# A change to a kernel

A Trainium2 kernel in raw Bass. Each change is traced through the code before it is run; then its result is given, and at the end why.

## The inputs

From the reference program:

~~~python
D_MODEL = 1024
BATCH = 1
SEQ = 512
DEPTH = 1
DEC_BATCH = 8
DEC_SEQ = 4
PAST_LEN = 4096
PAGE_SIZE = 128
MLSTM_WIDTH = D_MODEL // 2
MLSTM_HEADS = 4
MLSTM_DK = MLSTM_WIDTH // MLSTM_HEADS
MLSTM_DV = MLSTM_WIDTH // MLSTM_HEADS
CONV_WIDTH = D_MODEL - MLSTM_WIDTH
CONV_KERNEL = 31
CONV_GROUPS = 8
MIX_WIDTH = MLSTM_WIDTH + CONV_WIDTH
CHUNK = 64
IN_COLS = 4 * MLSTM_WIDTH + 2 * MLSTM_HEADS + 2 * CONV_WIDTH
PEER_HEADS = 8
N_KEYS = 128
N_EXPERTS = N_KEYS * N_KEYS
PEER_TOPK = 16
PEER_KEY_DIM = 256
PEER_HALF = PEER_KEY_DIM // 2
PEER_BLOCK = 256
EPS = 1e-6
kernel_name = 'hymba_mlstm_conformer_peer_step'
_drawn_inputs = setup_inputs
def setup_inputs(seed: int = 0) -> dict:
    key = jax.random.key(seed)
    ks = jax.random.split(key, 24)
    f32 = jnp.float32
    nrm = lambda k, s: jax.random.normal(k, s, dtype=f32)
    x_prompt = nrm(ks[0], (BATCH, SEQ, D_MODEL))
    x_sample = nrm(ks[1], (DEC_BATCH, DEC_SEQ, D_MODEL))
    state_C = 0.1 * nrm(ks[2], (DEPTH, DEC_BATCH, MLSTM_HEADS, MLSTM_DK, MLSTM_DV))
    state_n = 0.5 * nrm(ks[3], (DEPTH, DEC_BATCH, MLSTM_HEADS, MLSTM_DK))
    state_m = nrm(ks[4], (DEPTH, DEC_BATCH, MLSTM_HEADS))
    state_conv = 0.5 * nrm(ks[5], (DEPTH, DEC_BATCH, CONV_KERNEL - 1, CONV_WIDTH))
    norm_mix = 1.0 + 0.02 * nrm(ks[6], (DEPTH, D_MODEL))
    w_in = nrm(ks[7], (DEPTH, D_MODEL, IN_COLS)) * D_MODEL ** -0.5
    b_i = 0.1 * nrm(ks[8], (DEPTH, MLSTM_HEADS))
    b_f = 3.0 + 0.5 * nrm(ks[9], (DEPTH, MLSTM_HEADS))
    b_gates = jnp.concatenate([b_i, b_f], axis=-1)
    w_dw = nrm(ks[10], (DEPTH, CONV_KERNEL, CONV_WIDTH)) * CONV_KERNEL ** -0.5
    b_dw = 0.02 * nrm(ks[11], (DEPTH, CONV_WIDTH))
    gn_gain = 1.0 + 0.02 * nrm(ks[12], (DEPTH, CONV_WIDTH))
    gn_bias = 0.02 * nrm(ks[13], (DEPTH, CONV_WIDTH))
    w_out = nrm(ks[14], (DEPTH, MIX_WIDTH, D_MODEL)) * MIX_WIDTH ** -0.5
    norm_ffn = 1.0 + 0.02 * nrm(ks[15], (DEPTH, D_MODEL))
    w_query = nrm(ks[16], (DEPTH, D_MODEL, PEER_HEADS * PEER_KEY_DIM)) * D_MODEL ** -0.5
    keys1 = nrm(ks[17], (DEPTH, PEER_HEADS, N_KEYS, PEER_HALF)) * PEER_HALF ** -0.5
    keys2 = nrm(ks[18], (DEPTH, PEER_HEADS, N_KEYS, PEER_HALF)) * PEER_HALF ** -0.5
    u_experts = nrm(ks[19], (DEPTH, N_EXPERTS, D_MODEL)) * D_MODEL ** -0.5
    v_experts = 0.1 * nrm(ks[20], (DEPTH, N_EXPERTS, D_MODEL))
    norm_final = 1.0 + 0.02 * nrm(ks[21], (D_MODEL,))
    return {'x_prompt': x_prompt, 'x_sample': x_sample,
            'state_C': state_C, 'state_n': state_n, 'state_m': state_m, 'state_conv': state_conv,
            'norm_mix': norm_mix, 'w_in': w_in, 'b_gates': b_gates, 'w_dw': w_dw, 'b_dw': b_dw,
            'gn_gain': gn_gain, 'gn_bias': gn_bias, 'w_out': w_out, 'norm_ffn': norm_ffn,
            'w_query': w_query, 'keys1': keys1, 'keys2': keys2, 'u_experts': u_experts,
            'v_experts': v_experts, 'norm_final': norm_final}
def setup_inputs(seed=0):
    import zlib
    import numpy as np
    out = dict(_drawn_inputs(seed))
    spreads = {}
    factors = {'b_dw': 3.539, 'gn_gain': 5.921, 'gn_bias': 7.27, 'norm_ffn': 8.0, 'norm_final': 2.741}
    for name, (base, spread) in spreads.items():
        noise = np.random.default_rng([zlib.crc32(name.encode()), seed]).standard_normal(out[name].shape)
        drawn = base * np.exp(spread * noise) if base else spread * noise
        out[name] = __import__('jax').numpy.asarray(drawn.astype(out[name].dtype))
    for name, factor in factors.items():
        out[name] = (out[name] * factor).astype(out[name].dtype)
    return out
~~~

## The kernel

This version passes the check below. Parts that the changes do not touch are left out, as marked.

~~~python
import concourse.bass as bass
from concourse import mybir
from contextlib import ExitStack
D = 1024
KC = D // 128
SEQ, NB, NT = 512, 8, 4
NS = NB * NT
H = 4
CC = 4
TAPS = 31
HIST = TAPS - 1
QC = 16
PH = 8
TOPK = 16
PICKS = PH * TOPK
# ... lines 16 to 21 left out
TILES = [(NS, 0, 0), (128, NS, 0), (128, 0, 1), (128, 128, 1), (128, 256, 1)]
GROUPS = [(0, 1), (2, 3, 4)]
WIDTH = [NS + 128, 384]
GMAX = 384
XN_SLOT = [0, 1, 2, 3, 0]
N_IN, N_OUT = 24, 8
N_W = N_IN + N_OUT + QC
W_SLOTS = 4
KINDS_IN = [("g", c) if h == 0 else ("a", c) for c in range(CC) for h in range(2)] + \
           [("o", c) for c in range(H)] + [("k", c) for c in range(H)] + \
           [("q", c) for c in range(H)] + [("v", c) for c in range(H)]
U_SLOTS, V_SLOTS = 8, 4
N_PICK = [PICKS * NS // 128] + [PICKS] * 4
FIRST_PICK = [sum(N_PICK[:t]) for t in range(5)]
BLOCK = 8
def pp_jobs():
    jobs = []
    for g, tiles in enumerate(GROUPS):
        jobs += [("xT", t, half) for t in tiles for half in range(2)]
        jobs += [("gate_i", g), ("gate_f", g)]
        jobs += [("in", g, i) for i in range(N_IN)]
        jobs += [("mean", g, c) for c in range(CC)] + [("var", g, c) for c in range(CC)]
# ... lines 44 to 46 left out
        jobs += [("x2T", t, half) for t in tiles for half in range(2)]
        for c in range(QC):
            jobs += [("query", g, c), ("score", g, c)]
    return {name: n for n, name in enumerate(jobs)}
class Steps:
# ... lines 52 to 56 left out
    def done(self, but=0):
        if self.n - but > 0:
            self.engine.wait_ge(self.sem, self.n - but)
def build(nc, a, o):
    f32, u32 = mybir.dt.float32, mybir.dt.uint32
    ALU, ACT, AX = mybir.AluOpType, mybir.ActivationFunctionType, mybir.AxisListType
    ds = bass.ds
    J = pp_jobs()
    with ExitStack() as ctx:
        def sb(name, shape, dt=f32):
            return ctx.enter_context(nc.sbuf_tensor(name, shape, dt))
# ... lines 68 to 74 left out
            if len(dims) == 1:
                return flat
            names = " ".join(dims)
            return flat.rearrange(f"p ({names}) -> p {names}", **dims)
        W = sb("w_ring", [128, W_SLOTS, KC, 128])
        x = sb("x_res", [128, 5, D])
# ... lines 81 to 86 stand in the diff
        region = sb("region", [128, 3 * QC * 128])
        qT = view(region, 0, h=H, n=GMAX)
        kT = view(region, H * GMAX, h=H, n=GMAX)
        cv = view(region, 2 * H * GMAX, c=CC, n=GMAX)
        ct = view(region, 3 * H * GMAX, c=CC, n=GMAX)
        score = view(region, 0, t=3, c=QC, k=128)
        qry = mixT[:, 0:2, :]
        u_ring = sb("u_ring", [128, U_SLOTS * D])
        v_ring = sb("v_ring", [128, V_SLOTS * D])
        U = [u_ring[:, s * D:(s + 1) * D] for s in range(U_SLOTS)]
        V = [v_ring[:, s * D:(s + 1) * D] for s in range(V_SLOTS)]
        Cs = view(u_ring, 0, h=H, b=NB, e=128)
        us = view(v_ring, 0, c=CC, b=NB, w=HIST + NT)
# ... lines 100 to 102 left out
        keys = sb("keys_T", [128, QC, 128])
# ... lines 104 to 111 left out
        topv = view(scratch, 0, c=QC, k=TOPK)
        topi = view(scratch, 256, c=QC, k=TOPK)
        topf = view(scratch, 512, c=QC, k=TOPK)
        cand = view(scratch, 768, h=PH, c=CAND)
        ceid = view(scratch, 1168, h=PH, c=CAND)
        best = view(scratch, 1568, h=PH, k=TOPK)
        pos = view(scratch, 1696, h=PH, k=TOPK)
# ... lines 119 to 125 stand in the diff
        idxS = sb("expert_idx_spread", [128, N_PICK[0]], u32)
        subS = sb("score_spread", [128, N_PICK[0]])
        u_idx = sb("u_idx_now", [128, 2, BLOCK], u32)
        v_idx = sb("v_idx_now", [128, 2, BLOCK], u32)
        diag = sb("diag", [128, V_SLOTS, 128])
        ident = sb("ident", [128, 128])
# ... lines 132 to 148 left out
        wdw = sb("w_dw", [128, CC, TAPS])
        bdw = sb("b_dw", [128, CC])
        gng = sb("gn_gain", [128, CC])
        gnb = sb("gn_bias", [128, CC])
# ... lines 153 to 163 left out
        rstd = sb("rstd", [128, 3, 5])
        zsum = sb("z_sum", [128, PH])
# ... lines 166 to 178 left out
        sumsq1, rstd1, xs_ready = sem("sumsq1"), sem("rstd1"), sem("xs_ready")
        neg_f, log_f = sem("neg_f"), sem("log_f")
        u_ready, centred, squared, normed = sem("u_ready"), sem("centred"), sem("squared"), sem("normed")
        mix_c, conv_done, hist_ready = sem("mix_c"), sem("conv_done"), sem("hist_ready")
# ... lines 183 to 189 left out
        spread_x, spread_i = sem("spread_x"), sem("spread_i")
        scores_read, picked = sem("scores_read"), sem("picked")
        u_land = [sem(f"u_land{s}") for s in range(U_SLOTS)]
        v_land = [sem(f"v_land{s}") for s in range(V_SLOTS)]
        u_free, v_done, diag_ready = sem("u_free"), sem("v_done"), sem("diag_ready")
        staged = sem("staged")
# ... lines 196 to 202 left out
        def evacuated(eng, job):
            eng.wait_ge(pp_free[J[job] % 2], J[job] // 2 + 1)
# ... lines 205 to 215 left out
        def _(sp):
            def load_x(t):
                rows = TILES[t][0]
                src = a["x_sample"] if t == 0 else a["x_prompt"][(t - 1) * 128:t * 128, :]
                sp.dma_start(x[0:rows, t, :], src).then_inc(ld_x[t], 16)
# ... lines 221 to 232 left out
            for dst, name in ((wdw[:, :, :], "w_dw"), (bdw[:, :], "b_dw"), (gng[:, :], "gn_gain"),
                              (gnb[:, :], "gn_bias"), (m0[:, :], "state_m"), (nsm[:, :, :], "state_n"),
                              (us[:, :, :, 0:HIST], "conv_hist")):
                sp.dma_start(dst, a[name]).then_inc(ld_small, 16)
# ... lines 237 to 250 left out
            for s in range(1, 4):
                sp.dma_start(xn[NS * s:NS * (s + 1), 0, :], xn[0:NS, 0, :]).then_inc(spread_x, 16)
            sp.wait_ge(picked, 1)
            for s in range(4):
                part = slice(N_PICK[0] * s, N_PICK[0] * (s + 1))
                sp.dma_start(idxS[NS * s:NS * (s + 1), :], idx[0:NS, 0, part]).then_inc(spread_i, 16)
                sp.dma_start(subS[NS * s:NS * (s + 1), :], sub[0:NS, 0, part]).then_inc(spread_i, 16)
# ... lines 258 to 267 left out
            for t in range(5):
                sp.wait_ge(y_ready, t + 1)
                dst = o["y_s"] if t == 0 else o["y_p"][(t - 1) * 128:t * 128, :]
                sp.dma_start(dst, x[0:TILES[t][0], t, :]).then_inc(out_y, 16)
# ... lines 272 to 275 left out
        def _(pool):
# ... lines 277 to 286 left out
            const(pool.affine_select(out=ident[:, :], in_=ident[:, :], compare_op=ALU.not_equal, fill=1.0,
                                     base=0, pattern=[[-1, 128]], channel_multiplier=1))
            step(pool.affine_select(out=negS[:, :], in_=negS[:, :], compare_op=ALU.is_ge, fill=NEG,
                                    base=0, pattern=[[-4, NB], [0, NT]], channel_multiplier=1))
            step(pool.affine_select(out=bmask[:, :], in_=bmask[:, :], compare_op=ALU.is_ge, fill=0.0,
                                    base=0, pattern=[[-4, NB]], channel_multiplier=1))
            step(pool.iota(iota_i[:, :], [[1, CAND]], base=0, channel_multiplier=0))
            const(pool.affine_select(out=negP[:, :], in_=negP[:, :], compare_op=ALU.is_ge, fill=NEG,
                                     base=0, pattern=[[1, 128]], channel_multiplier=-1))
            const(pool.affine_select(out=sel[:, :, :], in_=sel[:, :, :], compare_op=ALU.not_equal, fill=1.0,
                                     base=0, pattern=[[-1, H], [0, 128]], channel_multiplier=1))
            for at, base, mul in ((0, 63, -1), (64, -64, 1)):
                const(pool.affine_select(out=halves[:, at:at + 64], in_=halves[:, at:at + 64], compare_op=ALU.is_ge,
                                         fill=0.0, base=base, pattern=[[0, 64]], channel_multiplier=mul))
# ... lines 301 to 312 left out
            const(pool.affine_select(out=negS[:, :], in_=negS[:, :], compare_op=ALU.is_ge, fill=NEG,
                                     base=0, pattern=[[4, NB], [1, NT]], channel_multiplier=-1))
            const(pool.affine_select(out=bmask[:, :], in_=bmask[:, :], compare_op=ALU.is_ge, fill=0.0,
                                     base=NT - 1, pattern=[[4, NB]], channel_multiplier=-1))
            const(pool.tensor_copy(iota[:, :], iota_i[:, :]))
            for s in range(4):
                ins = pool.affine_select(out=fold[:, :], in_=fold[:, :], compare_op=ALU.not_equal, fill=1.0,
                                         base=-NS * s, pattern=[[-1, NS]], channel_multiplier=1)
                if s < 3:
                    step(ins)
                    step.done()
                else:
                    const(ins)
# ... lines 326 to 355 stand in the diff
                n = J[name]
                if n >= 2:
                    pe.wait_ge(pp_free[n % 2], n // 2)
                return pp[n % 2]
            def transposes(name, src, rows, cols_of, count):
                p = job(name)
                for i in range(count):
                    ins = pe.transpose(p[:, i * 128:i * 128 + rows], cols_of(src, i), ident[0:rows, 0:rows])
                ins.then_inc(pp_full, 1)
# ... lines 365 to 367 left out
            def project(name, g, n, actT, rows_out):
                w = weights(n)
                p = job(name)
                if rows_out:
                    parts = [(i, TILES[t][0], TILES[t][1]) for i, t in enumerate(GROUPS[g])]
                else:
                    parts = [(0, 128, 0)]
                for i, rows, col in parts:
# ... lines 376 to 380 left out
                            ins = pe.matmul(p[:, 0:WIDTH[g]], w[:, k, :], actT[:, k, 0:WIDTH[g]],
                                            start=(k == 0), stop=(k == KC - 1))
                ins.then_inc(pp_full, 1)
            def inputs(g):
                for t in GROUPS[g]:
# ... lines 386 to 394 stand in the diff
                if g == 0:
                    pe.wait_ge(ld_small, 16 * 11)
                for kind, at in (("gate_i", 0), ("gate_f", H)):
                    p = job((kind, g))
                    for k in range(KC):
# ... lines 400 to 402 left out
                for i, (kind, _) in enumerate(KINDS_IN):
                    project(("in", g, i), g, g * N_W + i, xnT, kind in "ov")
            def conv_stats(g):
                n = WIDTH[g]
                pe.wait_ge(conv_done, g + 1)
                for c in range(CC):
                    p = job(("mean", g, c))
                    pe.matmul(p[:, 0:n], halves[:, :], cv[:, c, 0:n], start=True, stop=True).then_inc(pp_full, 1)
                for c in range(CC):
                    pe.wait_ge(squared, CC * g + c + 1)
                    p = job(("var", g, c))
                    pe.matmul(p[:, 0:n], halves[:, :], ct[:, c, 0:n], start=True, stop=True).then_inc(pp_full, 1)
            def attention(t):
                rows, col, g = TILES[t]
# ... lines 417 to 422 left out
                for kind, k in enumerate((1, 3, 4, 5)):
                    pe.transpose(pS[0:rows, 4 * kind:4 * kind + 4], R[:, k, 0:rows], ident[0:4, 0:4])
# ... lines 425 to 486 left out
            def outputs(g):
                pe.wait_ge(mix_c, CC * (g + 1))
# ... lines 489 to 492 left out
            def queries(g):
# ... lines 494 to 500 left out
                for t in GROUPS[g]:
                    for half in range(2):
                        evacuated(pe, ("x2T", t, half))
                if g == 0:
                    pe.wait_ge(ld_keys, 16)
                for c in range(QC):
                    project(("query", g, c), g, g * N_W + N_IN + N_OUT + c, xnT, False)
                    p = job(("score", g, c))
                    evacuated(pe, ("query", g, c))
                    for i, t in enumerate(GROUPS[g]):
                        rows, col, _ = TILES[t]
# ... lines 512 to 514 left out
            def experts(t):
                rows, _, g = TILES[t]
                if t:
                    pe.wait_ge(y_ready, t)
                for half in range(2):
                    pe.matmul(yps[0:rows, half * 512:(half + 1) * 512], ident[0:rows, 0:rows],
                              x[0:rows, t, half * 512:(half + 1) * 512], start=True, stop=True, skip_group_check=True)
                first = FIRST_PICK[t]
                with pe.Fori(0, N_PICK[t] // BLOCK) as i:
                    for r in range(BLOCK):
                        s = r % V_SLOTS
                        pe.wait_ge(v_land[s], i * (16 * BLOCK // V_SLOTS) + 16 * (first // V_SLOTS + r // V_SLOTS + 1))
                        pe.wait_ge(diag_ready, i * BLOCK + (first + r + 1))
                        for half in range(2):
                            ins = pe.matmul(yps[0:rows, half * 512:(half + 1) * 512], diag[:, s, 0:rows],
                                            V[s][:, half * 512:(half + 1) * 512], start=False, stop=True,
                                            skip_group_check=True)
                        ins.then_inc(v_done, 1)
            pe.wait_ge(consts, N_CONST)
            inputs(0)
            evacuated(pe, ("in", 0, N_IN - 1))
            evacuated(pe, ("in", 0, N_IN - 2))
# ... lines 537 to 543 left out
            evacuated(pe, ("in", 1, N_IN - 1))
            evacuated(pe, ("in", 1, N_IN - 2))
# ... lines 546 to 553 left out
        def _(act):
            step = Steps(act, s_act)
            A = act.activation
            def norm1(g):
                for t in GROUPS[g]:
                    rows = TILES[t][0]
                    act.wait_ge(ld_x[t], 16)
                    step.done()
                    step(A(xn[0:rows, XN_SLOT[t] if g == 0 else 2, :], x[0:rows, t, :], ACT.Square, accum_out=ss[0:rows, 0, t:t + 1]))
                step.done()
                lo, hi = GROUPS[g][0], GROUPS[g][-1] + 1
                A(ss[:, 0, lo:hi], ss[:, 0, lo:hi], ACT.Sqrt, bias=eps[:, :], scale=1.0 / D).then_inc(sumsq1, 1)
            def scale_x(g):
# ... lines 567 to 575 stand in the diff
                filled(act, job)
                if gain:
                    for i in range(4):
                        k = 4 * half + i
                        ins = A(xnT[:, k, col:col + rows], bank(job)[:, i * 128:i * 128 + rows], ACT.Copy, scale=gmix[:, k:k + 1])
                else:
                    ins = A(xnT[:, 4 * half:4 * half + 4, col:col + rows],
                            bank(job)[:, :].rearrange("p (i n) -> p i n", i=4)[:, :, 0:rows], ACT.Copy)
                ins.then_inc(free(job), 1)
            def inputs(g):
# ... lines 586 to 588 left out
                    act.wait_ge(ld_small, 16 * 11)
                for t in GROUPS[g]:
                    for half in range(2):
                        spread_T("xT", t, half, True)
                for at, (kind, bias) in enumerate((("gate_i", bi), ("gate_f", bf))):
                    job = (kind, g)
# ... lines 595 to 603 stand in the diff
                    if kind == "g":
                        ins = A(ct[:, c, 0:n], p[:, 0:n], ACT.Sigmoid)
                    elif kind == "a" and g == 0:
                        step(A(us[:, c, :, HIST:], p[:, 0:NS].rearrange("p (b t) -> p b t", t=NT), ACT.Copy))
                        ins = A(up[:, c, HIST:HIST + 128], p[:, NS:n], ACT.Copy)
                    elif kind == "a":
                        ins = A(up[:, c, HIST:HIST + n], p[:, 0:n], ACT.Copy)
                    elif kind == "k":
                        ins = A(kT[:, c, 0:n], p[:, 0:n], ACT.Copy, scale=128 ** -0.5)
                    elif kind == "q":
                        ins = A(qT[:, c, 0:n], p[:, 0:n], ACT.Copy)
                    else:
                        dst, f = (v, ACT.Copy) if kind == "v" else (sigo, ACT.Sigmoid)
                        if g == 0:
                            step(A(dst[0:NS, 0, c, :], p[0:NS, 0:128], f))
                            ins = A(dst[:, 1, c, :], p[:, 128:256], f)
                        else:
                            ins = A(dst[:, 0:3, c, :], p[:, 0:384].rearrange("p (t e) -> p t e", t=3), f)
# ... lines 622 to 624 left out
            def mixer(g):
                n = WIDTH[g]
                act.wait_ge(neg_f, g + 1)
                step(A(lf[:, 0:n], lf[:, 0:n], ACT.Exp))
                step.done()
                A(lf[:, 0:n], lf[:, 0:n], ACT.Ln, bias=1.0).then_inc(log_f, 1)
                for c in range(CC):
                    act.wait_ge(centred, CC * g + c + 1)
                    A(ct[:, c, 0:n], cv[:, c, 0:n], ACT.Square).then_inc(squared, 1)
                for c in range(CC):
                    job = ("var", g, c)
                    filled(act, job)
                    A(ct[:, c, 0:n], bank(job)[:, 0:n], ACT.Sqrt, bias=eps[:, :]).then_inc(free(job), 1)
                for c in range(CC):
                    act.wait_ge(normed, CC * g + c + 1)
                    A(mixT[:, CC + c, 0:n], cv[:, c, 0:n], ACT.Silu, bias=gnb[:, c:c + 1], scale=gng[:, c:c + 1]).then_inc(mix_c, 1)
                for t in GROUPS[g]:
                    rows, col, _ = TILES[t]
                    nb = NB if t == 0 else 1
                    act.wait_ge(rows_set, t + 1)
                    step(A(R[:, 3:6, 0:rows], R[:, 3:6, 0:rows], ACT.Exp))
                    A(decR[:, 0:nb], decR[:, 0:nb], ACT.Exp).then_inc(rows_exp, 1)
                    if t == 0:
                        act.wait_ge(att_b, 1)
                        A(BT, pB[:, 0:H * NS].rearrange("p (h n) -> p h n", h=H), ACT.Copy).then_inc(bt_copied, 1)
                    act.wait_ge(att_e, t + 1)
                    for h in range(H):
                        ins = A(att[0:rows, h, 0:rows], att[0:rows, h, 0:rows], ACT.Exp, bias=cols[0:rows, 0, h:h + 1])
# ... lines 653 to 655 left out
                    A(mixT[:, 0:H, col:col + rows], bank(job)[:, :].rearrange("p (h n) -> p h n", h=H)[:, :, 0:rows],
                      ACT.Copy).then_inc(free(job), 1)
                for t in GROUPS[g]:
                    rows = TILES[t][0]
                    evacuated(act, ("out", g, N_OUT - 1))
                    evacuated(act, ("out", g, N_OUT - 2))
                    if t == 4:
                        act.wait_ge(u_free, U_SLOTS + N_PICK[0])
                    step(A(xn[0:rows, XN_SLOT[t], :], x[0:rows, t, :], ACT.Square, accum_out=ss[0:rows, 1, t:t + 1]))
                    step.done()
                    A(ss[0:rows, 1, t:t + 1], ss[0:rows, 1, t:t + 1], ACT.Sqrt, bias=eps[0:rows, :], scale=1.0 / D).then_inc(sumsq2, 1)
            def queries(g):
                n = WIDTH[g]
                for t in GROUPS[g]:
                    for half in range(2):
                        spread_T("x2T", t, half, False)
                for c in range(QC):
                    job = ("query", g, c)
                    filled(act, job)
                    A(qry[:, c % 2, 0:n], bank(job)[:, 0:n], ACT.Copy).then_inc(free(job), 1)
                    job = ("score", g, c)
                    filled(act, job)
                    if g == 0:
                        step(A(score[0:NS, 0, c, :], bank(job)[0:NS, 0:128], ACT.Copy))
                        ins = A(score[:, 1, c, :], bank(job)[:, 128:256], ACT.Copy)
                    else:
                        ins = A(score[:, 0:3, c, :], bank(job)[:, 0:384].rearrange("p (t k) -> p t k", t=3), ACT.Copy)
                    ins.then_inc(free(job), 1)
            def gates(t):
                n = N_PICK[t]
                s = subS[:, :] if t == 0 else sub[:, t % 2, :]
                act.wait_ge(u_free, U_SLOTS + FIRST_PICK[t] + n)
                if t == 0:
                    act.wait_ge(spread_i, 16 * 8)
                step(A(s, s, ACT.Exp))
                A(dots[:, t % 2, 0:n], dots[:, t % 2, 0:n], ACT.Gelu).then_inc(z_act, 1)
            def diagonals(t):
                src = fold if t == 0 else ident
                w = NS if t == 0 else 128
                first = FIRST_PICK[t]
                act.wait_ge(z_ready, t + 1)
                with act.Fori(0, N_PICK[t] // BLOCK) as i:
                    for r in range(BLOCK):
                        act.wait_ge(v_done, i * BLOCK + (first + r + 1))
                        A(diag[:, r % V_SLOTS, 0:w], src[:, 0:w], ACT.Copy,
                          scale=z[:, t % 2, ds(i * BLOCK + r, 1)]).then_inc(diag_ready, 1)
            def final(t):
                rows = TILES[t][0]
                act.wait_ge(v_done, V_SLOTS + FIRST_PICK[t] + N_PICK[t])
                step(A(x[0:rows, t, :], yps[0:rows, :], ACT.Square, accum_out=ss[0:rows, 2, t:t + 1]))
                step.done()
                A(ss[0:rows, 2, t:t + 1], ss[0:rows, 2, t:t + 1], ACT.Sqrt, bias=eps[0:rows, :], scale=1.0 / D).then_inc(sumsq3, 1)
            act.wait_ge(consts, N_CONST)
            norm1(0)
            inputs(0)
            mixer(0)
            queries(0)
            inputs(1)
            gates(0)
            diagonals(0)
# ... lines 716 to 737 stand in the diff
                                win = src[:, c, :, j:j + NT]
                                out = out.rearrange("p (b t) -> p b t", t=NT)
                            else:
                                win = src[:, c, j:j + span.stop - span.start]
# ... lines 742 to 752 stand in the diff
                dve.reciprocal(rstd[:, 0, lo:hi], ss[:, 0, lo:hi]).then_inc(rstd1, 1)
            def mixer_first(g):
                n = WIDTH[g]
                evacuated(dve, ("gate_f", g))
                evacuated(dve, ("gate_i", g))
                dve.scalar_tensor_tensor(out=lf[:, 0:n], in0=rowsIF[:, 1, 0:n], scalar=-1.0, in1=rowsIF[:, 1, 0:n],
                                         op0=ALU.mult, op1=ALU.min).then_inc(neg_f, 1)
                last = ("in", g, 2 * CC - 1)
                evacuated(dve, last)
                evacuated(dve, ("in", g, 2 * CC - 2))
                if g == 0:
                    step(dve.tensor_tensor(us[:, :, :, HIST:], us[:, :, :, HIST:],
                                           ct[:, :, 0:NS].rearrange("p c (b t) -> p c b t", t=NT), ALU.mult))
                    dve.tensor_tensor(up[:, :, HIST:HIST + 128], up[:, :, HIST:HIST + 128], ct[:, :, NS:n],
                                      ALU.mult).then_inc(u_ready, 1)
                else:
                    dve.tensor_tensor(up[:, :, HIST:HIST + n], up[:, :, HIST:HIST + n], ct[:, :, 0:n],
# ... lines 770 to 776 stand in the diff
                step.done()
                if g == 0:
                    root1(1)
                    dve.tensor_copy(up[:, :, 0:HIST], up[:, :, 128:128 + HIST]).then_inc(hist_ready, 1)
                for c in range(CC):
# ... lines 782 to 785 left out
                    dve.nop(nofuse=True).then_inc(centred, 1)
                    dve.nop(nofuse=True).then_inc(free(job), 1)
                for c in range(CC):
                    evacuated(dve, ("var", g, c))
# ... lines 790 to 792 left out
            def rows_of(t):
                rows, col, g = TILES[t]
# ... lines 795 to 803 left out
                if sample:
                    step(dve.tensor_copy(gx, gg))
                    step.done()
                    first = bt(gx)[:, :, 0:1]
                    step(dve.tensor_tensor(first, first, m0[:, :].unsqueeze(2), ALU.max))
# ... lines 809 to 831 left out
            def attention(t):
                rows, col, g = TILES[t]
# ... lines 834 to 836 left out
                if t >= 1:
                    evacuated(dve, ("hT", t - 1))
# ... lines 839 to 884 left out
                if t == 0:
# ... lines 886 to 905 left out
                    dve.nop(nofuse=True).then_inc(att_done, 1)
                else:
# ... lines 908 to 915 left out
                    dve.nop(nofuse=True).then_inc(att_done, 1)
# ... lines 917 to 927 left out
            def norm2(t):
                rows = TILES[t][0]
                dve.wait_ge(sumsq2, t + 1)
                step(dve.reciprocal(rstd[0:rows, 1, t:t + 1], ss[0:rows, 1, t:t + 1]))
                step.done()
                if t == 0:
# ... lines 934 to 961 stand in the diff
                step(dve.tensor_single_scalar(first[:, :, 0, :], first[:, :, 0, :], 128.0, ALU.mult))
                step.done()
                for out, src in ((cand, vals), (ceid, first)):
                    for i, ni, nj, at in PAIRS:
                        shape = [rows, PH, ni, nj]
                        dst = out[0:rows, :, at:at + ni * nj]
                        if ni == 1:
                            step(dve.tensor_tensor(dst, src[:, :, 0, i:i + 1].broadcast_to([rows, PH, nj]), src[:, :, 1, 0:nj], ALU.add))
                        elif nj == 1:
                            step(dve.tensor_tensor(dst, src[:, :, 0, i:i + ni], src[:, :, 1, 0:1].broadcast_to([rows, PH, ni]), ALU.add))
                        else:
                            step(dve.tensor_tensor(dst.rearrange("p h (i j) -> p h i j", i=ni),
                                                   src[:, :, 0, i:i + ni].unsqueeze(3).broadcast_to(shape),
                                                   src[:, :, 1, 0:nj].unsqueeze(2).broadcast_to(shape), ALU.add))
                step.done()
                posu = pos[0:rows].bitcast(u32)
                for half in range(2):
                    k = slice(8 * half, 8 * half + 8)
                    for h in range(PH):
                        step(dve.max(best[0:rows, h, k], cand[0:rows, h, :]))
                    step.done()
                    for h in range(PH):
                        step(dve.max_index(posu[:, h, k], best[0:rows, h, k], cand[0:rows, h, :]))
                    if half == 0:
                        step.done()
                        for h in range(PH):
                            step(dve.match_replace(cand[0:rows, h, :], best[0:rows, h, k], cand[0:rows, h, :], LOW))
                        step.done()
                step.done()
                step(dve.tensor_copy(posf[0:rows], posu))
# ... lines 992 to 998 stand in the diff
                        step(dve.scalar_tensor_tensor(out=hit[0:rows, k % HITS, :], in0=iota[0:rows, :], scalar=posf[0:rows, h, k:k + 1],
# ... lines 1000 to 1007 stand in the diff
                    dve.wait_ge(spread_x, 48)
                    dve.wait_ge(xn_ready, 1)
                with dve.Fori(lo, hi) as i:
                    for r in range(BLOCK):
                        dve.wait_ge(u_land[r], i * 16 + 16 * (first // BLOCK + 1))
                        dve.scalar_tensor_tensor(out=U[r], in0=U[r], scalar=1.0, in1=xn[:, XN_SLOT[t], :],
                                                 op0=ALU.mult, op1=ALU.mult,
                                                 accum_out=dots[:, t % 2, ds(i * BLOCK + r, 1)]).then_inc(u_free, 1)
            def gates(t):
                n = N_PICK[t]
                nh = n // TOPK
                s = (subS[:, :] if t == 0 else sub[:, t % 2, :]).rearrange("p (h k) -> p h k", k=TOPK)
                zt = z[:, t % 2, 0:n]
                dve.wait_ge(z_act, t + 1)
                if t >= 2:
                    dve.wait_ge(diag_ready, FIRST_PICK[t - 1])
                step(dve.tensor_reduce(zsum[:, 0:nh], s, AX.X, ALU.add))
                step.done()
                step(dve.reciprocal(zsum[:, 0:nh], zsum[:, 0:nh]))
                step.done()
                step(dve.tensor_tensor(zt.rearrange("p (h k) -> p h k", k=TOPK), s, bc(zsum[:, 0:nh], 2, [128, nh, TOPK]), ALU.mult))
                step.done()
                dve.tensor_tensor(zt, zt, dots[:, t % 2, 0:n], ALU.mult).then_inc(z_ready, 1)
            def final(t):
                rows = TILES[t][0]
# ... lines 1033 to 1035 left out
                step(dve.reciprocal(rstd[0:rows, 2, t:t + 1], ss[0:rows, 2, t:t + 1]))
                step.done()
                dve.scalar_tensor_tensor(out=x[0:rows, t, :], in0=yps[0:rows, :], scalar=rstd[0:rows, 2, t:t + 1],
                                         in1=gain[0:rows, :], op0=ALU.mult, op1=ALU.mult).then_inc(y_ready, 1)
            dve.wait_ge(consts, N_CONST)
            dve.memset(credit[:, 0:1], 0.0).then_inc(u_free, U_SLOTS)
            dve.memset(credit[:, 1:2], 0.0).then_inc(v_done, V_SLOTS)
            root1(0)
            dve.wait_ge(ld_small, 16 * 11)
            mixer_first(0)
            for t in GROUPS[0]:
                rows_of(t)
                attention(t)
            for j in range(N_OUT):
# ... lines 1050 to 1082 stand in the diff
    import numpy as np
    import concourse.bacc as bacc
    from concourse.bass_utils import run_bass_kernel_spmd
    def chunks(w):
        k, n = w.shape
        return w.reshape(k // 128, 128, n // 128, 128).transpose(2, 1, 0, 3)
    w = H * 128
    wi = w_in[0]
    part = {"q": wi[:, 0:w], "k": wi[:, w:2 * w], "v": wi[:, 2 * w:3 * w], "o": wi[:, 3 * w:4 * w],
            "a": wi[:, 4 * w + 2 * H:4 * w + 2 * H + w], "g": wi[:, 4 * w + 2 * H + w:]}
    part = {name: chunks(p) for name, p in part.items()}
    w_all = np.concatenate([np.stack([part[kind][c] for kind, c in KINDS_IN]), chunks(w_out[0]), chunks(w_query[0])])
    chan = lambda p: p.reshape(CC, 128).T
    ins = {
# ... lines 1097 to 1101 left out
        "w_dw": w_dw[0].reshape(TAPS, CC, 128).transpose(2, 1, 0),
        "b_dw": chan(b_dw[0]), "gn_gain": chan(gn_gain[0]), "gn_bias": chan(gn_bias[0]),
        "state_C": state_C[0].transpose(2, 1, 0, 3), "state_n": state_n[0].transpose(2, 1, 0), "state_m": state_m[0].T,
        "conv_hist": state_conv[0].reshape(NB, HIST, CC, 128).transpose(3, 2, 0, 1),
        "keys_T": np.stack([keys1[0], keys2[0]], axis=1).reshape(QC, 128, 128).transpose(2, 0, 1),
        "norm_ffn": norm_ffn[0:1], "norm_final": norm_final.reshape(1, D),
        "u_experts": u_experts[0], "v_experts": v_experts[0],
    }
    outs = {"y_p": (SEQ, D), "y_s": (NS, D), "C_p": (128, H, 128), "n_p": (128, H), "m_p": (H, 1),
            "conv_p": (128, CC, HIST), "C_s": (128, H, NB, 128), "n_s": (128, H, NB), "m_s": (H, NB),
            "conv_s": (128, CC, NB, HIST)}
    nc = bacc.Bacc("TRN2", target_bir_lowering=False, num_devices=1)
    ins = {name: np.ascontiguousarray(p) for name, p in ins.items()}
    a = {name: nc.dram_tensor(f"in_{name}", p.shape, mybir.dt.from_np(p.dtype), kind="ExternalInput").ap()
         for name, p in ins.items()}
    o = {name: nc.dram_tensor(f"out_{name}", shape, mybir.dt.float32, kind="ExternalOutput").ap()
# ... lines 1118 to 1121 left out
    return (r["y_p"].reshape(1, SEQ, D), r["y_s"].reshape(NB, NT, D),
# ... lines 1123 to 1125 left out
            np.ascontiguousarray(r["conv_p"].transpose(2, 1, 0)).reshape(1, 1, HIST, CC * 128),
# ... lines 1127 to 1129 left out
            np.ascontiguousarray(r["conv_s"].transpose(2, 3, 1, 0)).reshape(1, NB, HIST, CC * 128))
~~~

## The check

Each version is built for the chip and then run in the instruction-level simulator with its race detector on. The run must end, and the outputs must be finite and agree with the reference within bounds. A version can fail by a data race, a semaphore race, a deadlock, NaN or inf, wrong values, a read of memory that it has not written, or a refusal by the build. The simulator fills memory that was never written with NaN and refuses most reads of bytes that still belong to an earlier tile.

## Change 1, to the kernel above

~~~diff
--- before.py
+++ after.py
@@ -81,6 +81,7 @@
         xn = sb("x_normed", [128, 4, D])
         xnT = sb("x_normed_T", [128, KC, GMAX])
         v = sb("v_rows", [128, 3, H, 128])
+        x4n = v[:, 0:2, :, :].rearrange("p t h e -> p (t h e)")
         sigo = sb("sig_o", [128, 3, H, 128])
         up = sb("u_prompt", [128, CC, HIST + GMAX])
         mixT = sb("mix_T", [128, KC, GMAX])
@@ -119,7 +120,7 @@
         posf = view(scratch, 1824, h=PH, k=TOPK)
         hit = view(scratch, 1952, k=HITS, c=CAND)
         eid = scratch[:, 2352:2480]
-        idx = sb("expert_idx", [128, 2, PICKS], u32)
+        idx = sb("expert_idx", [128, 3, PICKS], u32)
         sub = sb("score_minus_max", [128, 2, PICKS])
         dots = sb("dots", [128, 2, PICKS])
         z = sb("z", [128, 2, PICKS])
@@ -326,30 +327,41 @@
             assert n_const[0] == N_CONST
             pool.wait_ge(consts, N_CONST)
             turns = [0]
-            def gathers(t, table, now, ring, slots, land, freed):
-                src = idxS if t == 0 else idx[:, t % 2, :]
-                first, base = FIRST_PICK[t], turns[0]
-                with pool.Fori(0, N_PICK[t] // (2 * BLOCK)) as i:
+            rings = {"u": (a["u_experts"], u_idx, U, U_SLOTS, u_land, u_free),
+                     "v": (a["v_experts"], v_idx, V, V_SLOTS, v_land, v_done)}
+            def gathers(*streams):
+                n = len(streams)
+                base = turns[0]
+                blocks = streams[0][3] - streams[0][2]
+                with pool.Fori(0, blocks // 2) as i:
                     for h in range(2):
-                        pool.tensor_copy(now[:, h, :], src[:, ds(i * 2 * BLOCK + h * BLOCK, BLOCK)]).then_inc(staged, 1)
-                        pool.wait_ge(staged, i * 2 + (base + h + 1))
+                        for kind, t, lo, _ in streams:
+                            src = idxS if t == 0 else idx[:, t % 3, :]
+                            pool.tensor_copy(rings[kind][1][:, h, :],
+                                             src[:, ds(i * 2 * BLOCK + (lo + h) * BLOCK, BLOCK)]).then_inc(staged, 1)
+                        pool.wait_ge(staged, i * 2 * n + (base + (h + 1) * n))
                         for r in range(BLOCK):
-                            s = r % slots
-                            pool.wait_ge(freed, i * 2 * BLOCK + (h * BLOCK + r + first + 1))
-                            pool.nop(nofuse=True)
-                            pool.indirect_dma_start(
-                                out=ring[s], out_offset=None, in_=table,
-                                in_offset=bass.IndirectOffsetOnAxis(ap=now[:, h, r:r + 1], axis=0)
-                            ).then_inc(land[s], 16)
-                turns[0] += N_PICK[t] // BLOCK
+                            for kind, t, lo, _ in streams:
+                                table, now, ring, slots, land, freed = rings[kind]
+                                s = r % slots
+                                pool.wait_ge(freed, i * 2 * BLOCK + ((lo + h) * BLOCK + r + FIRST_PICK[t] + 1))
+                                pool.nop(nofuse=True)
+                                pool.indirect_dma_start(
+                                    out=ring[s], out_offset=None, in_=table,
+                                    in_offset=bass.IndirectOffsetOnAxis(ap=now[:, h, r:r + 1], axis=0)
+                                ).then_inc(land[s], 16)
+                turns[0] += n * blocks
             pool.wait_ge(out_s, 16 * 4)
-            for t in range(5):
-                if t == 0:
-                    pool.wait_ge(spread_i, 16 * 8)
-                else:
-                    pool.wait_ge(picked, t + 1)
-                gathers(t, a["u_experts"], u_idx, U, U_SLOTS, u_land, u_free)
-                gathers(t, a["v_experts"], v_idx, V, V_SLOTS, v_land, v_done)
+            pool.wait_ge(spread_i, 16 * 8)
+            gathers(("u", 0, 0, 4))
+            pool.wait_ge(picked, 2)
+            gathers(("u", 1, 0, 4))
+            gathers(("u", 1, 4, 8), ("v", 0, 0, 4))
+            gathers(("u", 1, 8, 16))
+            for t in range(1, 4):
+                pool.wait_ge(picked, t + 2)
+                gathers(("u", t + 1, 0, 16), ("v", t, 0, 16))
+            gathers(("v", 4, 0, 16))
         @block.tensor
         def _(pe):
             def job(name):
@@ -386,9 +398,8 @@
                     rows = TILES[t][0]
                     pe.wait_ge(xs_ready, t + 1)
                     for half in range(2):
-                        transposes(("xT", t, half), xn, rows,
-                                   lambda s, i, t=t, half=half, rows=rows:
-                                   s[0:rows, XN_SLOT[t], (4 * half + i) * 128:(4 * half + i + 1) * 128], 4)
+                        transposes(("xT", t, half), x4n if t == 4 else xn[0:rows, XN_SLOT[t], :], rows,
+                                   lambda s, i, half=half: s[:, (4 * half + i) * 128:(4 * half + i + 1) * 128], 4)
                 for t in GROUPS[g]:
                     for half in range(2):
                         evacuated(pe, ("xT", t, half))
@@ -567,9 +578,8 @@
                 act.wait_ge(rstd1, g + 1)
                 for t in GROUPS[g]:
                     rows = TILES[t][0]
-                    if t == 4:
-                        act.wait_ge(u_free, U_SLOTS + N_PICK[0])
-                    A(xn[0:rows, XN_SLOT[t], :], x[0:rows, t, :], ACT.Copy, scale=rstd[0:rows, 0, t:t + 1]).then_inc(xs_ready, 1)
+                    dst = x4n if t == 4 else xn[0:rows, XN_SLOT[t], :]
+                    A(dst, x[0:rows, t, :], ACT.Copy, scale=rstd[0:rows, 0, t:t + 1]).then_inc(xs_ready, 1)
             def spread_T(name, t, half, gain):
                 rows, col, _ = TILES[t]
                 job = (name, t, half)
@@ -595,9 +605,10 @@
                     filled(act, job)
                     A(rowsIF[:, at, 0:n], bank(job)[0:H, 0:n], ACT.Identity, bias=bias[:, :]).then_inc(free(job), 1)
                 if g == 1:
-                    act.wait_ge(scores_read, 2)
                     act.wait_ge(hist_ready, 1)
                 for i, (kind, c) in enumerate(KINDS_IN):
+                    if g == 1 and kind == "k" and c == 0:
+                        act.wait_ge(scores_read, 2)
                     job = ("in", g, i)
                     p = bank(job)
                     filled(act, job)
@@ -716,22 +727,24 @@
             final(0)
             mixer(1)
             queries(1)
+            gates(1)
             for t in range(1, 5):
-                gates(t)
                 diagonals(t)
+                if t < 4:
+                    gates(t + 1)
                 final(t)
         @block.vector
         def _(dve):
             step = Steps(dve, s_dve)
             def bc(ap, axis, shape):
                 return ap.unsqueeze(axis).broadcast_to(shape)
-            def conv(g):
+            def conv(g, pair):
                 if g == 0:
                     parts = [(us, slice(0, NS), True), (up, slice(NS, WIDTH[0]), False)]
                 else:
                     parts = [(up, slice(0, GMAX), False)]
                 for j in range(TAPS):
-                    for c in range(CC):
+                    for c in (2 * pair, 2 * pair + 1):
                         for src, span, sample in parts:
                             out = cv[:, c, span]
                             if sample:
@@ -742,11 +755,12 @@
                             if j == 0:
                                 step(dve.tensor_scalar(out, win, wdw[:, c, 0:1], bdw[:, c:c + 1], ALU.mult, ALU.add))
                             else:
-                                step.done(but=len(parts) * CC - 1)
+                                step.done(but=len(parts) * 2 - 1)
                                 step(dve.scalar_tensor_tensor(out=out, in0=win, scalar=wdw[:, c, j:j + 1], in1=out,
                                                               op0=ALU.mult, op1=ALU.add))
-                step.done()
-                dve.nop(nofuse=True).then_inc(conv_done, 1)
+                if pair == 1:
+                    step.done()
+                    dve.nop(nofuse=True).then_inc(conv_done, 1)
             def root1(g):
                 dve.wait_ge(sumsq1, g + 1)
                 lo, hi = GROUPS[g][0], GROUPS[g][-1] + 1
@@ -770,7 +784,8 @@
                                       ALU.mult).then_inc(u_ready, 1)
                 dve.wait_ge(u_ready, g + 1)
                 step.done()
-                conv(g)
+                conv(g, 0)
+                conv(g, 1)
                 dve.wait_ge(log_f, g + 1)
                 step(dve.scalar_tensor_tensor(out=rowsIF[:, 1, 0:n], in0=rowsIF[:, 1, 0:n], scalar=0.0, in1=lf[:, 0:n],
                                               op0=ALU.min, op1=ALU.subtract))
@@ -934,28 +949,30 @@
                     dve.wait_ge(ld_gains, 16)
                 dve.scalar_tensor_tensor(out=xn[0:rows, XN_SLOT[t], :], in0=x[0:rows, t, :], scalar=rstd[0:rows, 1, t:t + 1],
                                          in1=gain[0:rows, :], op0=ALU.mult, op1=ALU.mult).then_inc(xn_ready, 1)
-            def top_lists(t):
+            def top_lists(t, part):
                 rows, _, g = TILES[t]
                 s = score[0:rows, t - GROUPS[g][0]]
-                evacuated(dve, ("score", g, QC - 1))
-                evacuated(dve, ("score", g, QC - 2))
+                chunks = range(4 * part, 4 * part + 4)
+                evacuated(dve, ("score", g, chunks[-1]))
+                evacuated(dve, ("score", g, chunks[-2]))
                 topu = topi[0:rows].bitcast(u32)
                 for half in range(2):
                     k = slice(8 * half, 8 * half + 8)
-                    for c in range(QC):
+                    for c in chunks:
                         step(dve.max(topv[0:rows, c, k], s[:, c, :]))
                     step.done()
-                    for c in range(QC):
+                    for c in chunks:
                         step(dve.max_index(topu[:, c, k], topv[0:rows, c, k], s[:, c, :]))
                     if half == 0:
                         step.done()
-                        for c in range(QC):
+                        for c in chunks:
                             step(dve.match_replace(s[:, c, :], topv[0:rows, c, k], s[:, c, :], LOW))
                         step.done()
-                step.done()
-                dve.tensor_copy(topf[0:rows], topu).then_inc(scores_read, 1)
-                dve.wait_ge(scores_read, t + 1)
-            def pick(t):
+                if part == 3:
+                    step.done()
+                    dve.tensor_copy(topf[0:rows], topu).then_inc(scores_read, 1)
+                    dve.wait_ge(scores_read, t + 1)
+            def candidates(t):
                 rows = TILES[t][0]
                 first = topf[0:rows].rearrange("p (h s) k -> p h s k", s=2)
                 vals = topv[0:rows].rearrange("p (h s) k -> p h s k", s=2)
@@ -992,7 +1009,9 @@
                 step(dve.tensor_tensor(sub[0:rows, t % 2, :].rearrange("p (h k) -> p h k", h=PH), best[0:rows],
                                        best[0:rows, :, 0:1].broadcast_to([rows, PH, TOPK]), ALU.subtract))
                 step.done()
-                for h in range(PH):
+            def experts_of(t, part):
+                rows = TILES[t][0]
+                for h in range(4 * part, 4 * part + 4):
                     for k in range(TOPK):
                         if h or k >= HITS:
                             step.done(but=HITS - 1)
@@ -1000,8 +1019,12 @@
                                                       in1=ceid[0:rows, h, :], op0=ALU.is_equal, op1=ALU.mult,
                                                       accum_out=eid[0:rows, h * TOPK + k:h * TOPK + k + 1]))
                 step.done()
-                dve.tensor_copy(idx[0:rows, t % 2, :], eid[0:rows, :]).then_inc(picked, 1)
-                dve.wait_ge(picked, t + 1)
+                if part == 1:
+                    dve.tensor_copy(idx[0:rows, t % 3, :], eid[0:rows, :]).then_inc(picked, 1)
+                    dve.wait_ge(picked, t + 1)
+            def routing(t):
+                return ([lambda p=p: top_lists(t, p) for p in range(4)] + [lambda: candidates(t)] +
+                        [lambda p=p: experts_of(t, p) for p in range(2)])
             def dot_products(t, lo, hi):
                 first = FIRST_PICK[t]
                 if t == 0:
@@ -1050,33 +1073,44 @@
                 residual(0, j)
             for t in GROUPS[0]:
                 norm2(t)
-            top_lists(0)
-            pick(0)
-            top_lists(1)
+            for part in routing(0):
+                part()
+            lists, rest = routing(1)[0:4], routing(1)[4:]
+            for part in lists:
+                part()
             dot_products(0, 0, N_PICK[0] // BLOCK)
-            pick(1)
+            for part in rest:
+                part()
             gates(0)
             mixer_first(1)
-            per = N_PICK[1] // BLOCK // 4
             for i, t in enumerate(GROUPS[1]):
                 rows_of(t)
                 attention(t)
-                dot_products(1, i * per, (i + 1) * per)
+                dot_products(1, 2 * i, 2 * (i + 1))
             for j in range(N_OUT):
                 residual(1, j)
             for t in GROUPS[1]:
                 norm2(t)
             final(0)
-            dot_products(1, 3 * per, 4 * per)
+            lists, rest = routing(2)[0:4], routing(2)[4:]
+            dot_products(1, 6, 10)
+            lists[0]()
+            dot_products(1, 10, 12)
+            lists[1]()
+            dot_products(1, 12, 14)
+            lists[2]()
+            dot_products(1, 14, 16)
             gates(1)
+            for part in lists[3:] + rest:
+                part()
             for t in range(2, 5):
-                top_lists(t)
-                pick(t)
-                half = N_PICK[t] // BLOCK // 2
-                dot_products(t, 0, half)
+                parts = routing(t + 1) if t < 4 else []
+                for i in range(8):
+                    dot_products(t, 2 * i, 2 * i + 2)
+                    if i < len(parts):
+                        parts[i]()
+                gates(t)
                 final(t - 1)
-                dot_products(t, half, 2 * half)
-                gates(t)
             final(4)
 def kernel(x_prompt, x_sample, state_C, state_n, state_m, state_conv, norm_mix, w_in, b_gates, w_dw, b_dw,
            gn_gain, gn_bias, w_out, norm_ffn, w_query, keys1, keys2, u_experts, v_experts, norm_final):
~~~

### Trace

1. Hunks in order.
- a. `x4n`: new view of `v[:, 0:2]`, [128, 1024].
- b. `idx` grows to 3 slots (+512 B per partition).
- c. Pool `gathers` interleaves u and v streams; touches `staged`, `u_free`, `v_done`, `u_land`, `v_land`, `picked`, `u_idx`, `v_idx`.
- d. PE `xT` transposes of tile 4 read `x4n`.
- e. ACT `scale_x` writes `x4n` for t=4; the `u_free` wait goes.
- f. ACT `scores_read>=2` moves to ("k",0) of group 1.
- g. ACT tail: `gates(t+1)` moves before `final(t)`.
- h. `conv` split into pairs; `but` changes.
- i. `top_lists` in four parts; `pick` split into `candidates` and `experts_of`; `idx` slot t%3.
- j. DVE schedule reordered.

2. `x4n`. Is v slots 0,1 still read by `attention(0/1)` when `scale_x(1)` writes it? The call site of `scale_x` and the readers of `v` are left out. The removed wait `u_free >= U_SLOTS+N_PICK[0]` = 40 needs `dot_products(0)`, which needs picks made from `queries(0)`. In the passing code `scale_x(1)` therefore stands after `queries(0)` on ACT. `filled` on the score jobs follows `outputs(0)`, which follows attention. The later "v" evacuation of group 1 follows PE's `evacuated(pe, ("xT", t, half))`, so the transposes have read `x4n` by then. Shapes: `s[:, k*128:(k+1)*128]` with 128 rows for t=4, and `xn[0:rows, slot, :]` otherwise. Both are legal SBUF operands.

3. Hunk f. Which group-1 evacuations now run before `scores_read>=2`? "g", "a" and "o". "g" writes `ct = view(region, 3*H*GMAX)`, elements 4608..6143. In group 0 `score` slots 0 and 1 cover 0..4095. There is no overlap with `ct`, and `up` and `sigo` are separate tensors. `kT` (1536..3071) and `qT` (0..1535) come after the wait. `cv` (3072..4607) is written by DVE in `mixer_first(1)`, after `top_lists(1,3)` ends on `dve.wait_ge(scores_read, 2)`. No conflict.

4. `conv`. For g=0 there are 4 steps per j and `but=3`, so the step for the same output one j earlier is complete. For g=1 there are 2 steps and `but=1`, with the same result. Pair 1 at j=0 writes other channels. `conv_done` is raised once per group, after `step.done()`.

5. Parts. In `top_lists` for part<3 the last `max_index` is not awaited, but the next part touches other chunks, and part 3's `step.done()` covers all of them before the `topf` copy. `evacuated` on `chunks[-1]` and `chunks[-2]`: score jobs sit at stride 2 in `J`, so waiting on chunk 4p+3 covers the four. In `experts_of` part 1, `h=4` makes `if h or ...` true, so the `hit` ring wait holds.

6. Pool counts. N_PICK = [32,128,128,128,128] and FIRST_PICK = [0,32,160,288,416].
- `staged` bases run 0, 4, 8, 16, 24, 56, 88, 120. For n=2, i=0, h=0 the wait is base+2, covering both copies.
- u waits: u0 1..32; u1 33..64, 65..96, 97..160; u2 161..288; u4 ends at 544. These are contiguous.
- v waits: v0 1..32, v1 33..160, and so on.
- `lo` is a multiple of BLOCK, so slot r%8 and r%4 match the consumers' `u_land` and `v_land` counts.

7. Deadlock in the mixed call `("u",1,4,8),("v",0,0,4)`? U pick p (from 0) needs `u_free>=p+1`, i.e. p−7 products done. DVE does blocks 0..5 of tile 1 during attention, which is 32+48 = 80 products, and then stops for `final(0)`. At most U picks up to p=87 can issue; the last v0 pick r=31 follows U pick 64+31 = 95, which needs `u_free>=96`, i.e. 88 products.
- `u_free` = 8 + 80 = 88 when DVE reaches `final(0)`.
- So U pick 88 (wait value 89) blocks. It is the first pick of block lo+3 = 7 (32+56 = 88).
- Check against the code: i=1, h=1, r=0 gives 16 + (4+1)*8 + 0 + 32 + 1 = 89. In this r the u stream comes before v, so v0 picks 24..31 are not issued until DVE does product 81.

8. What DVE needs before product 81. The order is `dot_products(1,4,6)`, `residual(1,·)`, `norm2`, `final(0)`, and then `dot_products(1,6,10)`. DVE `final(0)` takes the reciprocal of `ss[.,2,0]` and reads `yps`; its wait lines (1033 to 1035) are left out. ACT `final(0)` waits `v_done >= V_SLOTS+0+32` = 36, which needs PE to finish all 32 v0 picks, and those need `v_land` for picks 24..31. It then raises `sumsq3`, the only printed signal for that `ss` value.

9. A tighter cycle that uses printed lines only. The ACT order is `gates(0)`, `diagonals(0)`, `final(0)`, `mixer(1)`.
- `diagonals(0)` waits `v_done >= r+1` up to 32, and `final(0)` waits for 36. So `mixer(1)` starts only after all v0 gathers land.
- DVE `mixer_first(1)` contains `dve.wait_ge(log_f, g+1)` = 2, raised only in ACT `mixer(1)`.
- DVE calls `mixer_first(1)` before any `dot_products(1, …)`. When DVE blocks there, `u_free` = 8 + 32 = 40.
- This corrects step 7: the 80 products are never reached.

10. Pool at that point. `gathers(("u",1,0,4))` comes before any v gather. Its waits are 33..64. Values 33..40 pass (block 0), and i=0, h=1, r=0 needs 8+0+32+1 = 41. That requires the first product of tile 1. No v0 gather has been issued.
- PE `experts(0)` waits `v_land[0]>=16`, so `v_done` stays at 4.
- ACT `diagonals(0)` passes r=0..3 and stops at `v_done>=5`.
- ACT never reaches `mixer(1)`, so `log_f` stays at 1.
- DVE stops in `mixer_first(1)`, so `u_free` stays at 40 and Pool stops at 41.
The diff context confirms `final(0)` directly before `mixer(1)` on ACT, unchanged. In the passing code the v0 gathers came right after u0, and that order is what broke this loop. The cycle Pool → DVE → ACT → PE → Pool holds on every schedule.

11. Accesses before the stall. Pool reads `idx[:,1]` after `picked>=2`. `idxS` is read after `spread_i`. `u_idx[:,h]` is rewritten two blocks later, as `freed` waits pace it. `dots[:,0]` goes through ACT `gates(0)` after `u_free>=40`. None shows an unordered pair.

12. Later places, never reached. `idx` slot (t+1)%3 is written while slots t%3 and (t−1)%3 are in use, so three slots fit. DVE `gates(t)` before `final(t-1)` matches ACT `gates(t+1)` before `final(t)`. `sub[:, t%2]` rewritten by `candidates(t+1)` follows DVE `gates(t-1)`.

13. Weighing. The riskiest new accesses before the stall, `x4n` and the earlier `ct` writes, are ordered or disjoint (steps 2 and 3). The wait cycle of steps 9 and 10 rests on printed lines and is certain on every schedule. The forecast is a deadlock, with Pool at `u_free>=41`, ACT at `v_done>=5` and DVE in `mixer_first(1)`.

Verdict before the run: it deadlocks (chance of passing: 2 in 100).

### Result

The version deadlocked.

~~~text
DeadlockException: Deadlock detected!
simulate(): machine quiescent with 6 timeline(s) still parked — deadlock:
  Core 0: ACT waits for PE, PE waits for PL, PL waits for DVE, DVE waits for ACT.
  The program has branches, so an instruction said to be still to come may never run.
  Core 0: ACT is stuck at I-11201 (FusedRegOps, just before kernel.py:711): v_done (Sem165) is 4 and must be >= 5. PE I-3383 (Matmult, kernel.py:540) would add 1, but comes 2 instructions after I-11187, where PE is stuck; 39 more instructions would add to it.
  Core 0: PE is stuck at I-11187 (FusedRegOps, just before kernel.py:540): v_land0 (Sem160) is 0 and must be >= 16. PL I-685 (DMACopy, kernel.py:349) would add 16, but comes 47 instructions after I-591, where PL is stuck; 19 more instructions would add to it.
  Core 0: PL is stuck at I-591 (EventSemaphore, just before kernel.py:349): u_free (Sem164) is 40 and must be >= 41. DVE I-7349 (TensorScalarPtr, kernel.py:1036) would add 1, but comes 58 instructions after I-7243, where DVE is stuck; 247 more instructions would add to it.
  Core 0: DVE is stuck at I-7243 (TensorScalarPtr, kernel.py:790): log_f (Sem121) is 1 and must be >= 2. ACT I-4809 (Activation, kernel.py:641) would add 1, but comes 19 instructions after I-11201, where ACT is stuck.
  Core 0: SP is stuck at I-239 (DMACopy, kernel.py:225): pp_full (Sem114) is 118 and must be >= 133. PE I-3434 (Matmult, kernel.py:421) would add 1, but comes 29 instructions after I-11187, where PE is stuck; 59 more instructions would add to it.
~~~

## Trying a fix

Steps 9 and 10 name this fault: Pool at `u_free` 40 < 41, DVE at `log_f` 1 < 2, ACT at `v_done` 4 < 5, PE at `v_land0` 0 < 16. Tile 0's four v blocks must precede any wait on tile 1's products.

~~~diff
--- before.py
+++ after.py
@@ -355,8 +355,7 @@
             pool.wait_ge(spread_i, 16 * 8)
             gathers(("u", 0, 0, 4))
+            gathers(("v", 0, 0, 4))
             pool.wait_ge(picked, 2)
-            gathers(("u", 1, 0, 4))
-            gathers(("u", 1, 4, 8), ("v", 0, 0, 4))
-            gathers(("u", 1, 8, 16))
+            gathers(("u", 1, 0, 16))
             for t in range(1, 4):
                 pool.wait_ge(picked, t + 2)
~~~

The v0 gathers now depend only on tile 0's products and gates, so ACT can reach `mixer(1)`. Their waits stay 1..32, u1's 33..160, and `turns` still ends at the same total. Mixed calls for tiles 1 to 3 remain; their gates precede the final they might block. The new risk is a hidden race in `x4n`, the early group 1 evacuations or the split routing, partly behind left-out lines. The traced orders favour a pass. Chance of passing: 84 in 100.

The patched version passed the check.

The run confirms that the wait cycle is gone; the patched version was not run on a chip. It cures the fault and gives up the mixed call for tiles 1 and 0, with tile 1's first u block behind the v gathers of tile 0. The forecast's "depend only on tile 0's products and gates" is false: DVE runs `rest` of `routing(1)` before `gates(0)`. No run tested the other hunks alone.

## Why change 1 failed

The rule comes from the code. Pool issues in program order, and each gather waits on its ring's `freed` semaphore. A gather that ACT needs therefore cannot stand behind a wait that depends on ACT's later work. Before the change, the v gathers of tile 0 followed its u gathers directly, ahead of tile 1's.

A chip would hang too (not run): the Trainium skill, Debugging Trainium Hangs, names unsatisfiable semaphore waits as a cause of hangs.

The trace in hindsight. Steps 9 and 10 decided it.

Step 6 is false in "`lo` is a multiple of BLOCK": `lo` counts blocks and is 4 in the mixed call. The first pick of a call, `lo * BLOCK` within its tile, is the multiple, so its conclusion about the slots holds.

Step 12 is false in "`sub[:, t%2]` rewritten by `candidates(t+1)`": that call writes slot (t+1)%2, the slot of tile t−1. The ordering after `gates(t-1)` holds.

Step 7 is false in saying that DVE completes 80 products and reaches `final(0)` with `u_free` at 88, as step 9 itself noted. The stall that steps 7 and 8 named, at `u_free >= 89` in the mixed call, is never reached. The patched version drops that call and lacks it.

Step 2 rested on the left-out `scale_x` call site and readers of `v`, and step 8 on the left-out waits of DVE `final`. Step 10 assumed PE's left-out order; the message confirms that PE was stuck at `v_land0`. The patched version keeps `x4n` and the moved `scores_read` wait and passed, which settles those for the simulator only.

To carry over. When ring-fed gathers on one queue are reordered, compute the first `freed` wait that exceeds the credits plus the consumption reachable so far. Then check whether the next consumption depends, through other engines, on a gather now queued behind that wait.
